# A change to a kernel

A Trainium2 kernel in Tile. Each change is traced through the code before it is run; then its result is given, and at the end why.

## The inputs

From the reference program:

~~~python
D_MODEL = 1024
BATCH = 1
SEQ = 512
DEPTH = 2
N_MIXERS = 3
HEAD_DIM = 64
DIFF_HEADS = D_MODEL // (2 * HEAD_DIM)
ATTN_QBLOCK = 128
DIL_HEADS = D_MODEL // HEAD_DIM
DIL_PATTERNS = ((128, 1), (512, 4), (2048, 16))
DIL_QBLOCK = 64
RWKV_HEADS = D_MODEL // HEAD_DIM
DECAY_LORA = 64
AAA_LORA = 64
GATE_LORA = 128
MEM_LEN = 256
XATT_HEADS = 4
D_FF = 2816
CONV_WIDTH = 3
ALPHA = (2 * DEPTH) ** 0.25
BETA = (8 * DEPTH) ** -0.25
LN_EPS = 1e-5
GN_EPS = 64e-5
NEG_INF = -1e30
N_A = len(range(0, DEPTH, N_MIXERS))
N_B = len(range(1, DEPTH, N_MIXERS))
N_C = len(range(2, DEPTH, N_MIXERS))
kernel_name = "hybrid_diff_dilated_rwkv7_encoder"
_drawn_inputs = setup_inputs
def setup_inputs(seed: int = 0) -> dict:
    key = jax.random.key(seed)
    keys = iter(jax.random.split(key, 48))
    D, F, H, N = D_MODEL, D_FF, RWKV_HEADS, HEAD_DIM
    G = len(DIL_PATTERNS)
    inv = D ** -0.5
    def normal(shape, scale):
        return jax.random.normal(next(keys), shape, jnp.float32) * scale
    def uniform(shape, lo, hi):
        return jax.random.uniform(next(keys), shape, jnp.float32, lo, hi)
    return {
        "x": normal((BATCH, SEQ, D), 1.0),
        "mem": normal((BATCH, MEM_LEN, D), 1.0),
        "diff_w_qkv": normal((N_A, D, 3 * D), inv),
        "diff_lambda": normal((N_A, 4, HEAD_DIM), 0.1),
        "diff_subln": 1.0 + normal((N_A, 2 * HEAD_DIM), 0.02),
        "diff_w_o": normal((N_A, D, D), inv * BETA),
        "dil_w_qkv": normal((N_B, D, G * 3 * D), inv),
        "dil_w_o": normal((N_B, D, D), inv * BETA),
        "rwkv_mu": uniform((N_C, 2, 6, D), 0.0, 1.0),
        "rwkv_w_rkv": normal((N_C, 3, D, D), inv),
        "rwkv_w0": uniform((N_C, 2, D), -5.0, 0.0),
        "rwkv_w1": normal((N_C, 2, D, DECAY_LORA), inv),
        "rwkv_w2": normal((N_C, 2, DECAY_LORA, D), 0.1 * DECAY_LORA ** -0.5),
        "rwkv_a0": normal((N_C, 2, D), 0.1),
        "rwkv_a1": normal((N_C, 2, D, AAA_LORA), inv),
        "rwkv_a2": normal((N_C, 2, AAA_LORA, D), 0.1 * AAA_LORA ** -0.5),
        "rwkv_g1": normal((N_C, 2, D, GATE_LORA), inv),
        "rwkv_g2": normal((N_C, 2, GATE_LORA, D), GATE_LORA ** -0.5),
        "rwkv_k_k": 0.85 + normal((N_C, 2, D), 0.02),
        "rwkv_k_a": 1.0 + normal((N_C, 2, D), 0.02),
        "rwkv_r_k": normal((N_C, H, N), 0.1),
        "rwkv_gn_g": 1.0 + normal((N_C, D), 0.02),
        "rwkv_gn_b": normal((N_C, D), 0.02),
        "rwkv_w_o": normal((N_C, D, D), inv * BETA),
        "xatt_w_q": normal((DEPTH, D, D), inv),
        "xatt_w_kv": normal((DEPTH, D, 2 * D), inv),
        "xatt_w_o": normal((DEPTH, D, D), inv * BETA),
        "ffn_w_in": normal((DEPTH, D, 2 * F), inv),
        "ffn_conv_w": normal((DEPTH, CONV_WIDTH, F), CONV_WIDTH ** -0.5),
        "ffn_conv_b": normal((DEPTH, F), 0.02),
        "ffn_w_out": normal((DEPTH, F, D), F ** -0.5 * BETA),
        "ln_g": 1.0 + normal((DEPTH, 3, D), 0.02),
        "ln_b": normal((DEPTH, 3, D), 0.02),
    }
def setup_inputs(seed=0):
    import zlib
    import numpy as np
    out = dict(_drawn_inputs(seed))
    spreads = {}
    factors = {'diff_lambda': 8.0, 'diff_subln': 22.925, 'ffn_conv_b': 8.0}
    for name, (base, spread) in spreads.items():
        noise = np.random.default_rng([zlib.crc32(name.encode()), seed]).standard_normal(out[name].shape)
        drawn = base * np.exp(spread * noise) if base else spread * noise
        out[name] = jnp.asarray(drawn.astype(out[name].dtype))
    for name, factor in factors.items():
        out[name] = (out[name] * factor).astype(out[name].dtype)
    return out
~~~

## The kernel

This version passes the check below. Parts that the changes do not touch are left out, as marked.

~~~python
from contextlib import ExitStack
import numpy as np
import concourse.bass as bass
import concourse.tile as tile
from concourse import mybir
from concourse._compat import with_exitstack
F32 = mybir.dt.float32
F32R = mybir.dt.float32r
BF16 = mybir.dt.bfloat16
AF = mybir.ActivationFunctionType
ALU = mybir.AluOpType
AX = mybir.AxisListType
D = 1024
SEQ = 512
MEM = 256
FF = 2816
NJ = FF // 128
DH = 8
LH = 16
XH = 4
ALPHA = 4.0 ** 0.25
EPS = 1e-5
NEG = -1e30
LOOK = 4
LEAD = 0.05
LEADF = 0.4
LEADX = 0.35
NORM = 7000
V1_AT = 2
LATER = -30
TURN0, TURNS, VALUES = 0.2, 0.2, 0.95
LAG = 2
UB = 3
# ... lines 34 to 45 stand in the diff
def _n_unit(w, u, half):
    return _kt(w[u * 256:(u + 1) * 256, half * 512:(half + 1) * 512])
def _nat_units(w):
    return [_n_unit(w, u, half) for half in range(2) for u in range(w.shape[0] // 256)]
def _out_units(w):
    nu = w.shape[0] // 256
    return [_n_unit(w, u, half) for u, half in _out_order(nu)]
def _out_order(nu):
    if nu > 4:
        return [(u, half) for u in range(nu) for half in range(2)]
    return [(0, 0), (1, 0), (0, 1), (1, 1), (2, 0), (2, 1), (3, 0), (3, 1)]
def _t_unit(w, c0):
    return _kt(w[:, c0:c0 + 128])
def _wall(i):
    u = []
    def cross(l):
        wq, wkv, wo = i["xatt_w_q"][l], i["xatt_w_kv"][l], i["xatt_w_o"][l]
        memT = i["mem"][0].T
        a = [_kt(memT[h * 512:(h + 1) * 512]) for h in range(2)]
        b = [_t_unit(wkv, m * 128) for m in range(8)]
        b += _nat_units(wkv[:, D:])
        b += [_t_unit(wq, m * 128) for m in range(8)]
        return a, b + _out_units(wo)
    def ffn(l):
        wi, wo = i["ffn_w_in"][l], i["ffn_w_out"][l]
        a = []
# ... lines 72 to 78 stand in the diff
        u += [_kt(xT[n * 256:(n + 1) * 256]), vu[n]]
    for h in range(DH):
        u += [_t_unit(w, h * 128), _t_unit(w, D + h * 128)]
        if h == V1_AT:
            u += vu[4:]
    a, b = cross(0)
# ... lines 85 to 118 stand in the diff
    PS = bass.MemoryType.PSUM
    const = ctx.enter_context(tc.tile_pool(name="const", bufs=1))
    acts = ctx.enter_context(tc.tile_pool(name="acts", bufs=2))
    wp = ctx.enter_context(tc.tile_pool(name="wp", bufs=6))
    st = ctx.enter_context(tc.tile_pool(name="st", bufs=4))
    dram = ctx.enter_context(tc.tile_pool(name="dram", bufs=1, space=bass.MemoryType.DRAM))
    pa = ctx.enter_context(tc.tile_pool(name="pa", bufs=2, space=PS))
    ctx.enter_context(tc.manual_schedule(engines={mybir.EngineType.PE}))
    ident = const.tile([128, 128], F32, name="ident")
    mhalf = const.tile([128, 4], F32, name="mhalf")
    nc.vector.memset(mhalf, -0.5)
    nc.scalar.copy(mhalf, mhalf)
    warm = wp.tile([128, 1024], BF16, tag="wlo", name="warm")[:, :512]
    nc.vector.memset(warm, 0.0)
    ps = pa.tile([128, 512], F32, tag="a", name="ps_a")
# ... lines 134 to 138 left out
    def fetch(n, parts=1, eng=nc.sync):
        raw = wp.tile([128, 1024], F32, tag="raw", name=f"raw{state['n']}", bufs=4)
        o = state["off"]
        src = wall[o:o + 128 * n].rearrange("(p n) -> p n", n=n)
        for c in range(parts):
            f = sl(c, n // parts)
            state["dma"] = eng.dma_start(raw[:, f], src[:, f])
# ... lines 146 to 149 left out
        hi = wp.tile([128, 1024], F32R, tag="whi", name=f"whi{state['n']}")
        lo = wp.tile([128, 1024], F32R, tag="wlo", name=f"wlo{state['n']}")
        return hi, lo
    def split(n):
        raw = fetch(n)
        hi, lo = halves()
        with tc.high_priority(offset=LATER):
            evac(raw[:, :n], hi[:, :n], lo[:, :n])
        return hi, lo
    def expect(*items):
        plan.extend(items)
    def pump(k):
        while plan and len(queue) < k:
            if callable(plan[0]):
                if not plan[0]():
                    break
                plan.pop(0)
            else:
                queue.append(split(plan.pop(0)))
    def unit():
        pump(1 + look["n"])
        return queue.pop(0)
    def evac(ps, hi, lo, scale=None):
        if scale is None:
            nc.scalar.copy(hi, ps)
            nc.vector.tensor_tensor(lo, ps, hi.bitcast(F32), op=ALU.subtract)
        else:
            nc.scalar.mul(hi, ps, scale)
            nc.vector.scalar_tensor_tensor(lo, ps, scale, hi.bitcast(F32), op0=ALU.mult, op1=ALU.subtract)
    pe = {"now": 0.0}
    due = []
    def tick(dt):
        pe["now"] += dt
        while due and due[0][0] <= pe["now"]:
            due.pop(0)[1]()
# ... lines 185 to 187 left out
    def mm3(ps, ah, al, bh, bl, start, stop):
        nc.tensor.matmul(ps, ah, bh, start=start, stop=False)
        nc.tensor.matmul(ps, ah, bl, start=False, stop=False)
        nc.tensor.matmul(ps, al, bh, start=False, stop=stop)
        n = 1
        for d in ps.shape[1:]:
            n *= d
        tick(max(3 * 216 * n // 512, 324))
    def bank(pool, tag):
        return pool.tile([128, 512], F32, tag=tag, name="ps_" + tag)
    def sl(k, n=128):
        return slice(k * n, k * n + n)
    def t_proj(ps, act, n=SEQ):
        xh, xl = act
        wh, wl = unit()
# ... lines 203 to 205 left out
    class Halves:
# ... lines 207 to 210 left out
        def half(self, hf):
            xh, xl = self.act
# ... lines 213 to 217 left out
        for _ in gen:
# ... lines 219 to 225 left out
    def weave(main, fills, lead):
        cur, spent = 0, 0.0
        for pos in main:
            while cur < min(int(pos), len(fills)):
                run(fills[cur][0])
                cur, spent = cur + 1, 0.0
            while cur < len(fills):
                gen, total = fills[cur][:2]
                goal = (pos + (fills[cur] + (lead,))[2] - cur) * total
                d = 0
                while spent < goal and d is not None:
                    d = next(gen, None)
                    spent += d or 0
                if d is not None:
                    break
                cur, spent = cur + 1, 0.0
        for fill in fills[cur:]:
            run(fill[0])
# ... lines 244 to 256 left out
    class OutNorm:
# ... lines 258 to 261 left out
        def part(self, u, q, hf):
            wh, wl = self.us[u, hf]
# ... lines 264 to 278 left out
        def finish(self, banks, first, res, last, turns, lead_in, rows=None):
            ln, nu = self.ln, self.nk // 2
            with ExitStack() as c:
                if rows is None:
                    tp = c.enter_context(tc.tile_pool(name=f"tail{ln}", bufs=1, reuse_waits="tile"))
# ... lines 284 to 327 left out
        def norm(self, q, xs, gb, dst, tmp, sq):
            sm = st.tile([128, 6], F32, name="sm6", tag="sm6")
# ... lines 330 to 345 left out
        def turn(self, q, n, xs, act, ps):
            tps = ps.rearrange("p (a b) -> p a b", b=128)
            for k in range(4):
                nc.tensor.transpose(tps[:, k, :], xs[:, sl(n * 4 + k)], ident)
            pe["now"] += 440
            d = (slice(None), sl(n, 4), sl(q))
            with tc.high_priority(offset=URGENT):
                evac(tps, act[0][d], act[1][d])
# ... lines 354 to 367 left out
    def mem_values(mt, kv, pz):
        mh, ml = mt
        for hf in range(2):
            pss = [bank(pz, "o") for q in range(2)]
            for u in range(4):
                wh, wl = unit()
# ... lines 374 to 380 left out
    def stack_q(ps, q0, q1, s0, s1):
        a, b = slice(0, 64), slice(64, 128)
        nc.scalar.mul(q0[a, :], ps[a, :], s0)
        nc.scalar.mul(q1[b, :], ps[b, :], s1)
        nc.vector.scalar_tensor_tensor(q0[b, :], ps[a, :], s0, q0[a, :].bitcast(F32), op0=ALU.mult, op1=ALU.subtract)
        nc.vector.scalar_tensor_tensor(q1[a, :], ps[b, :], s1, q1[b, :].bitcast(F32), op0=ALU.mult, op1=ALU.subtract)
    def stack_k(ps, k0, k1, kl):
        a, b = slice(0, 64), slice(64, 128)
        nc.scalar.copy(k0[a, :], ps[a, :])
        nc.scalar.copy(k1[b, :], ps[b, :])
        nc.vector.tensor_tensor(kl[a, :], ps[a, :], k0[a, :].bitcast(F32), op=ALU.subtract)
        nc.vector.tensor_tensor(kl[b, :], ps[b, :], k1[b, :].bitcast(F32), op=ALU.subtract)
        nc.scalar.copy(k0[b, :], ps[a, :])
        nc.scalar.copy(k1[a, :], ps[b, :])
    def stacked_scores(Ss, t, qs, ks, kl):
        for c, S in enumerate(Ss):
            nc.tensor.matmul(S, qs[c][:, t], ks[c], start=True, stop=False)
        for c, S in enumerate(Ss):
            h = sl(c, 64)
            nc.tensor.matmul(S, qs[c][h, t], kl[h, :], start=False, stop=True)
    def diff_attention(act, oT, pz, vp, ap, on_):
        V = vp.tile([128, 4, D], F32, name="V")
        tab = vp.tile([128, 896], F32, name="tabf")
# ... lines 404 to 408 left out
        def vproj0():
            pss = [bank(pa, "a") if q < 2 else bank(pz, "o") for q in range(4)]
            xh, xl = act
            for u in range(4):
                n = 1 if u else 2
                raws = fetch(1024, n), fetch(1024, n, nc.sync if u else nc.scalar)
                wh, wl = halves()
# ... lines 416 to 427 left out
        def vproj1():
            us = [unit() for _ in range(4)]
            for q in range(4):
                ps = bank(pa, "a")
                for k in range(8):
                    wh, wl = us[k // 2]
# ... lines 434 to 437 left out
        qk = {}
        def proj(h):
            sc = 0.125 * 2.0 ** (h + 1)
            ps = bank(pa, "a")
            yield from t_proj(ps, act)
            q = [ap.tile([128, 512], F32R, tag=f"q{c}", name="q") for c in range(2)]
            stack_q(ps, q[0], q[1], sc, sc)
            ps = bank(pa, "a")
            yield from t_proj(ps, act)
            k = [ap.tile([128, 512], F32R, tag=f"k{c}", name="k") for c in range(3)]
            stack_k(ps, *k)
            qk[h] = q, k[:2], k[2]
            if h == V1_AT:
                yield from vproj1()
        def scores(h, q):
            slope = 2.0 ** -(h + 1)
            es = []
            sm = st.tile([128, 2], F32, name="sm")
            Ss = [bank(pz, "s") for c in range(2)]
            stacked_scores(Ss, sl(q), *qk[h])
            for c, S in enumerate(Ss):
                u = ap.tile([128, 512], F32, tag=f"u{c}", name="u", bufs=UB if c == 0 else 2)
                m = st.tile([128, 1], F32, tag=f"m{c}", name="m")
                nc.vector.tensor_tensor_reduce(out=u, in0=S, in1=tab[:, (3 - q) * 128:(7 - q) * 128],
                                               scale=-slope, scalar=3.0e38, op0=ALU.add, op1=ALU.min, accum_out=m)
                nc.scalar.activation(u, u, AF.Exp, bias=m, scale=-1.0, accum_out=sm[:, c:c + 1])
                es.append(u)
            rc = st.tile([128, 3], F32, name="rc", bufs=6)
            nc.vector.reciprocal(rc[:, 0:2], sm)
            nc.vector.scalar_tensor_tensor(rc[:, 2:3], rc[:, 1:2], nlam, sm[:, 0:1], op0=ALU.mult, op1=ALU.mult)
            nc.vector.scalar_tensor_tensor(es[0], es[1], rc[:, 2:3], es[0], op0=ALU.mult, op1=ALU.add)
            return es[0], rc[:, 0:1]
        def turn(p):
            tp = bank(pz, "t").rearrange("p (a b) -> p a b", b=128)
            for k in range(4):
                nc.tensor.transpose(tp[:, k, :], p[:, sl(k)], ident)
            PT = ap.tile([128, 4, 128], F32, tag="PT", name="PT")
            nc.scalar.copy(PT, tp)
            return PT
        def values(h, q, PT, rc, on):
            o = bank(pz, "o")[:, :128]
            for k in range(4):
                nc.tensor.matmul(o, PT[:, k, :], V[:, k, sl(h)], start=k == 0, stop=k == 3)
            sq = ap.tile([128, 128], F32, tag="sq", name="sq")
            ss = st.tile([128, 2], F32, name="ss")
            nc.scalar.activation(sq, o, AF.Square, scale=rc, accum_out=ss[:, 0:1])
            nc.vector.tensor_scalar(ss[:, 1:2], ss[:, 0:1], 1.0 / 128, EPS, op0=ALU.mult, op1=ALU.add)
            rr = st.tile([128, 1], F32, name="rr")
            nc.gpsimd.tensor_tensor(rr, ss[:, 1:2], mhalf[:, 0:1], op=ALU.pow)
            nc.vector.tensor_tensor(rr, rr, rc, op=ALU.mult)
            nc.vector.scalar_tensor_tensor(on[:, q, :], o, rr, sub, op0=ALU.mult, op1=ALU.mult)
        def close(h, on):
            tp = bank(pz, "t")
            for q in range(4):
                nc.tensor.transpose(tp[:, sl(q)], on[:, q, :], ident)
            evac(tp, oT[0][:, h, :], oT[1][:, h, :])
        late = on_.early(1, lambda: [bank(pz, "s") for _ in range(2)])
        def main():
            n = 4 * DH
            P, PT, on = {}, {}, {}
            for i in range(n + LAG + 2):
                seg = min(i // 4, DH - 1)
                base = (i - 4 * seg) / (4.0 if seg < DH - 1 else LAG + 5.0)
                step = 1.0 / 12 if seg < DH - 1 else 1.0 / (3 * LAG + 15)
                yield seg + base
                if i < n:
                    P[i] = scores(i // 4, i % 4)
                else:
                    take(late, 1900)
                yield seg + base + step
                j = i - LAG
                if 0 <= j < n:
                    p, rc = P.pop(j)
                    PT[j] = turn(p), rc
                yield seg + base + 2 * step
                j = i - LAG - 1
                if 0 <= j < n:
                    if j % 4 == 0:
                        on[j // 4] = ap.tile([128, 4, 128], F32, tag="on", name="on")
                    values(j // 4, j % 4, *PT.pop(j), on[j // 4])
                j = i - LAG - 2
                if 0 <= j < n and j % 4 == 3:
                    close(j // 4, on.pop(j // 4))
        vproj0()
        with tc.issue_after(state["dma"].ins):
            nc.sync.dma_start(tab, tabf)
            nc.sync.dma_start(ident, eye)
            nc.sync.dma_start(sub, bass.AP(subln.tensor, subln.offset, [[0, 128], [1, 128]]))
            nc.sync.dma_start(lm, bass.AP(lam.tensor, lam.offset, [[0, 128], [64, 4], [1, 64]]))
        nc.vector.tensor_scalar_mul(sub, sub, 0.8)
        nc.vector.tensor_tensor(lp[:, 0, :], lm[:, 0, :], lm[:, 1, :], op=ALU.mult)
        nc.vector.tensor_tensor(lp[:, 1, :], lm[:, 2, :], lm[:, 3, :], op=ALU.mult)
        nc.vector.reduce_sum(ls[:, 0:2], lp, axis=AX.X)
        nc.scalar.activation(ls[:, 2:4], ls[:, 0:2], AF.Exp)
        nc.vector.scalar_tensor_tensor(nlam, ls[:, 3:4], -0.2, ls[:, 2:3], op0=ALU.add, op1=ALU.subtract)
        run(proj(0))
        weave(main(), [(proj(h + 1), 10368 * (3 if h + 1 == V1_AT else 1)) for h in range(DH - 1)]
# ... lines 535 to 560 stand in the diff
        psS, pt = pools()
        def proj(p):
            r = led if p == 0 else []
            for n in range(len(r), 6):
# ... lines 565 to 644 stand in the diff
    def cross_attention(act, kv, oT, pz, ap, on_):
        kh, kl, vh, vl = kv
        qs = {}
        def proj(h):
            qh = ap.tile([128, 2, 512], F32R, tag="xqh", name="xqh")
            ql = ap.tile([128, 2, 512], F32R, tag="xql", name="xql")
            for n in range(2):
                ps = bank(pa, "a")
                yield from t_proj(ps, act)
                evac(ps, qh[:, n, :], ql[:, n, :], 0.0625)
            qs[h] = qh, ql
        def scores(h, q):
            qh, ql = qs[h]
            t = sl(q)
            S = bank(pz, "s")[:, :MEM]
            for e in range(2):
                m = 2 * h + e
                mm3(S, qh[:, e, t], ql[:, e, t], kh[:, m, :], kl[:, m, :], e == 0, e == 1)
            mx = st.tile([128, 1], F32, tag="m", name="mx")
            nc.vector.reduce_max(mx, S, axis=AX.X, negate=True)
            e_ = ap.tile([128, MEM], F32, tag="e", name="e", bufs=4)
            sm = st.tile([128, 2], F32, name="sm")
            nc.scalar.activation(e_, S, AF.Exp, bias=mx, scale=1.0, accum_out=sm[:, 0:1])
            nc.vector.reciprocal(sm[:, 1:2], sm[:, 0:1])
            nc.vector.tensor_scalar_mul(e_, e_, sm[:, 1:2])
            return e_
        def values(h, PT):
            for e in range(2):
                o = bank(pz, "o")
                for k in range(2):
                    cc = slice(h * 256 + e * 128, h * 256 + e * 128 + 128)
                    mm3(o, vh[:, k, cc], vl[:, k, cc], PT[0][:, k, :], PT[1][:, k, :], k == 0, k == 1)
                evac(o, oT[0][:, 2 * h + e, :], oT[1][:, 2 * h + e, :])
        late = on_.early(1, lambda: [bank(pz, "s") for _ in range(2)])
        def main():
            n = 4 * XH
            es, tp, PT = {}, None, {}
            for i in range(n + 3):
                seg = min(i // 4, XH - 1)
                base = (i - 4 * seg) / (4.0 if seg < XH - 1 else 6.0)
                step = 1.0 / 8 if seg < XH - 1 else 1.0 / 12
                yield seg + base
                if i < n:
                    es[i] = scores(i // 4, i % 4)
                else:
                    take(late, 2000)
                yield seg + base + step
                j = i - 1
                if 0 <= j < n:
                    h, q = j // 4, j % 4
                    if q == 0:
                        PT[h] = [ap.tile([128, 2, 512], F32R, tag="PT" + x, name="PT" + x) for x in "hl"]
                    if q % 2 == 0:
                        tp = bank(pz, "t").rearrange("p (a b) -> p a b", b=256)
                    e_ = es.pop(j)
                    for k in range(2):
                        nc.tensor.transpose(tp[:, k, sl(q % 2)], e_[:, sl(k)], ident)
                    if q % 2 == 1:
                        f = sl(q // 2, 256)
                        evac(tp, PT[h][0][:, :, f], PT[h][1][:, :, f])
                j = i - 2
                if 0 <= j < n and j % 4 == 3:
                    values(j // 4, PT.pop(j // 4))
        run(proj(0))
        weave(main(), [(proj(h + 1), 10368) for h in range(XH - 1)]
              + [(on_.early(0, lambda: [bank(pa, "a") for _ in range(2)]), 7000, 0.4)], LEADX)
        run(late)
    def ffn(l, act, pz, hs, led):
        with ExitStack() as c:
            gp = c.enter_context(tc.tile_pool(name=f"gp{l}", bufs=2, reuse_waits="tile"))
            cw = gp.tile([128, NJ, 4], F32, name="cw", bufs=1)
            nc.scalar.dma_start(cw, conv[l])
# ... lines 717 to 728 stand in the diff
                hi, lo = hs(j)
                nc.scalar.copy(hi, h)
                nc.vector.tensor_tensor(lo, h, hi.bitcast(F32), op=ALU.subtract)
            led.half(1)
            pss = led.pss
            tail(0, pss[0], pss[1])
            tail(1, pss[2], pss[3])
            for j in range(2, NJ):
                pg, pv = bank(pa, "a"), bank(pz, "o")
                run(t_proj(pg, act))
                run(t_proj(pv, act))
                tail(j, pg, pv)
    def others(name):
        return tc.tile_pool(name=name, bufs=2, space=PS, reuse_waits="tile")
    act = new_act("x")
    res = xin
    mems = [{}, {}]
    U = [1024] * 8
    for l in range(2):
        if l == 0:
# ... lines 749 to 755 stand in the diff
        mt_kv = mems[l]
        oT = new_act(f"o{l}")
        o_ = oT
        on = OutNorm(3 * l, 8, lambda k, o_=o_: (o_[0][:, k, :], o_[1][:, k, :]))
        with ExitStack() as cz:
            c2, c3 = ExitStack(), ExitStack()
            def memory():
                kvp = c2.enter_context(tc.tile_pool(name=f"kv{l}", bufs=1, reuse_waits="tile"))
                kv = [kvp.tile([128, 8, MEM] if n < 2 else [128, 2, D], F32R, name=f"kv{n}") for n in range(4)]
                mp = c3.enter_context(tc.tile_pool(name=f"mp{l}", bufs=1, reuse_waits="tile"))
                mt_kv["mt"] = [mp.tile([128, 8, MEM], F32R, name="m" + x) for x in "hl"]
                return kv
            if l == 0:
                pz = cz.enter_context(others("pz0"))
                with ExitStack() as c:
                    vp = c.enter_context(tc.tile_pool(name="vp0", bufs=1, reuse_waits="tile"))
                    ap = c.enter_context(tc.tile_pool(name="ap0", bufs=2, reuse_waits="tile"))
                    diff_attention(act, oT, pz, vp, ap, on)
                kv = memory()
                act, res, _ = on.finish(lambda q: [bank(pz, "t" if q == 2 else "o") for _ in range(2)],
                                        [(((0, 0), (1, 0)), (2, 3))], res, False,
                                        lambda q: (pa, "a") if q == 0 else (pz, "s"),
                                        lambda a: mem_keys(mt_kv["mt"], kv, range(3)))
            else:
# ... lines 780 to 786 stand in the diff
                        two, pt = dil_attention(act, oT, pools, vp, ap, on, led)
                    kv = memory()
                    act, res, _ = on.finish(lambda q: two() if q == 2 else [bank(pt, "t") for _ in range(2)],
                                            [(((0, 0), (1, 0)), (2, 3))], res, False,
                                            lambda q: two if q else (pa, "a"),
                                            lambda a: mem_keys(mt_kv["mt"], kv, range(3)))
                pz = cz.enter_context(others("pz1"))
            with c3:
                mem_keys(mt_kv["mt"], kv, range(3, 8))
                mem_values(mt_kv["mt"], kv, pz)
            oT = new_act(f"c{l}")
            o2 = oT
            on = OutNorm(3 * l + 1, 8, lambda k, o_=o2: (o_[0][:, k, :], o_[1][:, k, :]))
            with ExitStack() as c:
                ap = c.enter_context(tc.tile_pool(name=f"xa{l}", bufs=2, reuse_waits="tile"))
                cross_attention(act, kv, oT, pz, ap, on)
            act, res, led = on.finish(lambda q: [bank(pz, "t" if q == 2 else "o") for _ in range(2)],
                                      [(((0, 0), (1, 0)), (2, 3))], res, False,
                                      lambda q: (pa, "a") if q == 0 else (pz, "s"),
                                      lambda a: Halves([bank(pa, "a"), bank(pz, "o"), bank(pa, "a"), bank(pz, "o")], a))
            c2.close()
            with ExitStack() as c:
                fp = c.enter_context(tc.tile_pool(name=f"ff{l}", bufs=1, reuse_waits="tile"))
# ... lines 810 to 814 left out
                where = [(pa, "a"), (pz, "s"), (pz, "t"), (pz, "o")]
                first = [(us, qs) for us in [((0, 0), (0, 1), (1, 0), (1, 1))] for qs in ((1, 2), (0, 3))]
                first += [(((u, 0), (u, 1)), (1, 2, 0, 3)) for u in range(2, 8)]
                act, res, led = OutNorm(3 * l + 2, NJ, hs).finish(
                    lambda q: [bank(*where[q]) for _ in range(2)], first, res, l == 1,
                    lambda q: where[q] if q < 2 else (pz, "s"),
                    lambda a: Halves([bank(pa, "a"), bank(pa, "a"), bank(pz, "t"), bank(pz, "t")], a) if a else None,
                    lambda n, dt=F32: fp.tile([128, D], dt, tag=f"g{n}", name="row"))
            if l == 0:
                cpz = cz.pop_all()
def kernel(**inputs):
    import concourse.bacc as _bacc
    import concourse.tile as _tile
    from concourse import mybir as _mybir
    from concourse.bass_utils import run_bass_kernel_spmd as _run
    i = {k: np.asarray(v) for k, v in inputs.items()}
    tabf, tabd, eye = _tables()
# ... lines 832 to 838 stand in the diff
        "lngb": np.stack([i["ln_g"].reshape(6, D), i["ln_b"].reshape(6, D)], axis=1),
        "tabf": tabf,
        "tabd": tabd,
        "eye": eye,
    }
    nc = _bacc.Bacc("TRN2", target_bir_lowering=False, num_devices=1)
    arrays, args = {}, []
    for name, a in ins.items():
        a = np.ascontiguousarray(a)
        arrays[f"in_{name}_dram"] = a
        args.append(nc.dram_tensor(f"in_{name}_dram", a.shape, _mybir.dt.from_np(a.dtype), kind="ExternalInput").ap())
    args.append(nc.dram_tensor("out_0_dram", (SEQ, D), F32, kind="ExternalOutput").ap())
# ... lines 851 to 854 stand in the diff
~~~

## The check

Each version is built for the chip and then run in the instruction-level simulator with its race detector on. The run must end, and the outputs must be finite and agree with the reference within bounds. A version can fail by a data race, a semaphore race, a deadlock, NaN or inf, wrong values, a read of memory that it has not written, or a refusal by the build. The simulator fills memory that was never written with NaN and refuses most reads of bytes that still belong to an earlier tile. Tile gives a tile its slot at its first write; tiles of one tag take their slots in the order in which the code first writes them, while other ready work may be reordered; a deadlock over slots is found when the kernel is built.

## Change 1, to the kernel above

~~~diff
--- before.py
+++ after.py
@@ -34,12 +34,7 @@
 URGENT = 400
 WARM = 8
 PUMP = (0, 1, 2, 4)
-def _perm(a):
-    n = a.shape[-1]
-    return a.reshape(32, 4, 4, n).transpose(2, 1, 0, 3).reshape(SEQ, n)
-def _unperm(a):
-    n = a.shape[-1]
-    return a.reshape(4, 4, 32, n).transpose(2, 1, 0, 3).reshape(SEQ, n)
+V_PLAN = {0: ((1, 0), (0, 0)), 2: ((1, 1),), 3: ((0, 1),), 4: ((1, 2),), 6: ((1, 3),)}
 def _kt(a):
     k, n = a.shape
     return a.reshape(k // 128, 128, n).transpose(1, 0, 2).reshape(128, -1)
@@ -72,7 +67,7 @@
         for j in range(NJ):
             a += [_t_unit(wi, j * 128), _t_unit(wi, FF + j * 128)]
         return a + _out_units(wo)
-    xT = _perm(i["x"][0]).T
+    xT = i["x"][0].T
     w = i["diff_w_qkv"][0]
     vu = _nat_units(w[:, 2 * D:])
     for n in range(4):
@@ -85,34 +80,34 @@
     o = _out_units(i["diff_w_o"][0])
     u += o + a + b + ffn(0)
     w = i["dil_w_qkv"][0]
+    def qk(p):
+        return [_t_unit(w, (3 * g + s) * D + p * 128) for g in range(3) for s in range(2)]
+    def wide(cols):
+        v = np.concatenate([w[:, c:c + n] for c, n in cols], axis=1)
+        return [_kt(v[n * 256:(n + 1) * 256]) for n in range(4)]
     for p in range(LH // 2):
-        for g in range(3):
-            for s in range(2):
-                u.append(_t_unit(w, (3 * g + s) * D + p * 128))
-        v = np.concatenate([w[:, (3 * g + 2) * D + p * 128:(3 * g + 2) * D + (p + 1) * 128]
-                            for g in range(3)], axis=1)
-        u += [_kt(v[n * 256:(n + 1) * 256]) for n in range(4)]
+        u += qk(p)
+        for kind, n in V_PLAN.get(p, ()):
+            if kind == 0:
+                u += wide([(2 * D + n * 512, 512)])
+            else:
+                u += wide([((3 * g + 2) * D + (2 * n + j) * 128, 128) for j in range(2) for g in (1, 2)])
     a, b = cross(1)
     o = _out_units(i["dil_w_o"][0])
     u += o + a + b + ffn(1)
     return np.concatenate([np.ascontiguousarray(a).ravel() for a in u])
 def _tables():
-    p = np.arange(SEQ)
-    r, s, w = p // 128, (p // 32) % 4, p % 32
-    t = 16 * w + 4 * s + r
-    s1, w1 = s[:128], w[:128]
-    dt = 16 * (w1[:, None] - w1[None]) + 4 * (s1[:, None] - s1[None])
-    full = np.concatenate([-np.abs(dt - dr) for dr in range(-3, 4)], axis=1)
-    dil = np.zeros((128, 4, 768), np.float32)
-    uu = 4 * w1 + s1
-    for q in range(4):
-        d0 = np.abs(t[q * 128:(q + 1) * 128, None] - t[None])
-        dil[:, q, :512] = np.where(d0 <= 64, -d0, NEG)
-        d1 = np.abs(uu[:, None] - uu[None])
-        dil[:, q, 512:640] = np.where(d1 <= 64, -4 * d1, NEG)
-        d2 = np.abs(w1[:, None] - w1[None])
-        dil[:, q, 640:] = np.where(s1[:, None] == s1[None], -16 * d2, NEG)
-    return full.astype(np.float32), dil.astype(np.float32).reshape(128, -1), np.eye(128, dtype=np.float32)
+    p, j = np.arange(128)[:, None], np.arange(896)[None]
+    full = -np.abs(p + 384 - j)
+    k = np.arange(256)[None]
+    inner = np.abs(64 + p - k)
+    last = np.where((p < 64) & (k >= 128), np.abs(p + 192 - k), 9999)
+    edge = np.where((p >= 64) & (k < 128), np.abs(p - 64 - k), last)
+    near = [np.where(d <= 64, -d, NEG) for d in (inner, edge)]
+    d = np.abs(p - np.arange(128)[None])
+    far = [np.where(d <= 64, -4 * d, NEG), np.where(d % 4 == 0, -4 * d, NEG)]
+    dil = np.concatenate(near + far, axis=1)
+    return full.astype(np.float32), dil.astype(np.float32), np.eye(128, dtype=np.float32)
 @with_exitstack
 def encoder(ctx: ExitStack, tc: tile.TileContext, wall, xin, lam, subln, conv, lngb, tabf, tabd, eye, out):
     nc = tc.nc
@@ -535,26 +530,28 @@
               + [(on_.early(0, lambda: [bank(pa, "a") for _ in range(2)]), 7776)], LEADF)
         run(late)
     def dil_attention(act, oT, pools, vp, ap, on_, led):
-        tab = vp.tile([128, 4, 768], F32, name="tabd")
-        nc.scalar.dma_start(tab.rearrange("p a b -> p (a b)"), tabd)
+        tab = vp.tile([128, 768], F32, name="tabd")
+        nc.scalar.dma_start(tab, tabd)
         NP = LH // 2
-        qkv = {}
+        qk, v0, v12, st0, st12, O = {}, {}, {}, {}, {}, {}
+        def keys(x, b):
+            return x[:, b:b + 2, :] if b < 3 else x[:, ::3, :]
+        def classes(x):
+            return x.rearrange("p (k r) -> p r k", r=4)
         def place(p, g, s, ps):
             sc = [0.125 * 2.0 ** ((2 * p + c + 1) / 2.0) for c in range(2)]
-            if g == 0 and s == 0:
-                q = [ap.tile([128, 512], F32R, tag=f"q{c}", name="q") for c in range(2)]
-                stack_q(ps, q[0], q[1], sc[0], sc[1])
-                return q
-            if g == 0:
-                k = [ap.tile([128, 512], F32R, tag=f"k{c}", name="k") for c in range(3)]
-                stack_k(ps, *k)
-                return k
-            f = ap.tile([128, 512], F32, tag=f"f{g}{s}", name="f")
+            f = ap.tile([128, 4, 128], F32, tag=f"f{g}{s}", name="f")
             if s == 0:
                 for c in range(2):
-                    nc.scalar.mul(f[sl(c, 64), :], ps[sl(c, 64), :], sc[c])
+                    h = sl(c, 64)
+                    if g:
+                        nc.scalar.mul(f[h], classes(ps)[h], sc[c])
+                        continue
+                    flat = f.rearrange("p a b -> p (a b)")
+                    nc.scalar.mul(flat[h, 0:448], ps[h, 64:512], sc[c])
+                    nc.scalar.mul(flat[h, 448:512], ps[h, 0:64], sc[c])
             else:
-                nc.vector.tensor_copy(f, ps)
+                nc.vector.tensor_copy(f, classes(ps) if g else ps.rearrange("p (a b) -> p a b", b=128))
             return f
         led.half(1)
         led = [place(0, n // 2, n % 2, ps) for n, ps in enumerate(led.pss)]
@@ -565,80 +562,136 @@
                 ps = bank(pa, "a")
                 yield from t_proj(ps, act)
                 r.append(place(p, n // 2, n % 2, ps))
-            us = [unit() for _ in range(4)]
-            V = ap.tile([128, 4, 384], F32, tag="V", name="V")
-            for q in range(4):
-                ps = bank(pa, "a")[:, :384]
-                for k in range(8):
-                    wh, wl = us[k // 2]
-                    w = sl(k % 2, 384)
-                    mm3(ps, act[0][:, k, sl(q)], act[1][:, k, sl(q)], wh[:, w], wl[:, w], k == 0, k == 7)
-                    yield 486
-                (nc.scalar.copy if q % 2 else nc.vector.tensor_copy)(V[:, q, :], ps)
-            qkv[p] = r, V
-        def scores(p, q):
-            (q0, k0, q1, k1, q2, k2), V = qkv[p]
-            t = sl(q)
-            Ss = [psS.tile([128, 1024], F32, tag="s", name="S") for c in range(2)]
-            stacked_scores([S[:, :512] for S in Ss], t, q0, k0[:2], k0[2])
-            for q_, k_, f in ((q1, k1, slice(512, 640)), (q2, k2, slice(640, 768))):
-                for c, S in enumerate(Ss):
-                    b = sl(c, 64)
-                    nc.tensor.matmul(S[:, f], q_[b, t], k_[b, t], start=True, stop=True)
+            qk[p] = r
+            for kind, n in V_PLAN.get(p, ()):
+                us = [unit() for _ in range(4)]
+                Vs = (v12 if kind else v0)[n] = []
+                for q in range(4):
+                    ps = bank(pa, "a")
+                    for k in range(8):
+                        wh, wl = us[k // 2]
+                        w = sl(k % 2, 512)
+                        xh, xl = ((classes(x[:, k, :])[:, q, :] if kind else x[:, k, sl(q)]) for x in act)
+                        mm3(ps, xh, xl, wh[:, w], wl[:, w], k == 0, k == 7)
+                        yield 648
+                    V = ap.tile([128, 512], F32, tag=f"V{kind}", name="V", bufs=6)
+                    (nc.scalar.copy if q % 2 else nc.vector.tensor_copy)(V, ps)
+                    Vs.append(V)
+        def scores(p, v):
+            (q0, k0, q1, k1, q2, k2) = qk[p]
+            if v == 0:
+                st0[p] = ap.tile([128, 4, 4], F32, tag="st0", name="st0")
+                st12[p] = ap.tile([128, 4, 4], F32, tag="st12", name="st12")
+            bs = 2 * v, 2 * v + 1
+            Ss = {(b, c): psS.tile([128, 512], F32, tag="s", name="S") for b in bs for c in range(2)}
+            for b in bs:
+                for q_, k_, f in ((q0, keys(k0, b), slice(0, 256)), (q1, k1[:, b, :], slice(256, 384)),
+                                  (q2, k2[:, b, :], slice(384, 512))):
+                    for c in range(2):
+                        h = sl(c, 64)
+                        nc.tensor.matmul(Ss[b, c][:, f], q_[h, b, :], k_[h], start=True, stop=True)
             us = []
-            for c, S in enumerate(Ss):
-                u = ap.tile([128, 768], F32, tag="u", name="u", bufs=3)
-                m = st.tile([128, 1], F32, tag="m", name="m")
+            for (b, c), S in Ss.items():
+                u = ap.tile([128, 512], F32, tag="u", name="u", bufs=4)
                 slope = 2.0 ** (-(2 * p + c + 1) / 2.0)
-                nc.vector.tensor_tensor_reduce(out=u, in0=S[:, :768], in1=tab[:, q, :], scale=-slope,
-                                               scalar=3.0e38, op0=ALU.add, op1=ALU.min, accum_out=m)
-                sm = st.tile([128, 2], F32, name="sm")
-                nc.scalar.activation(u, u, AF.Exp, bias=m, scale=-1.0, accum_out=sm[:, 0:1])
-                nc.vector.reciprocal(sm[:, 1:2], sm[:, 0:1])
-                nc.vector.tensor_scalar_mul(u, u, sm[:, 1:2])
+                for n, s in enumerate((st0[p], st12[p])):
+                    f = sl(n, 256)
+                    t = tab[:, 512:768] if n else tab[:, sl(b // 3, 256)]
+                    m = s[:, b, 2 * c:2 * c + 1]
+                    nc.vector.tensor_tensor_reduce(out=u[:, f], in0=S[:, f], in1=t, scale=-slope,
+                                                   scalar=3.0e38, op0=ALU.add, op1=ALU.min, accum_out=m)
+                    nc.scalar.activation(u[:, f], u[:, f], AF.Exp, bias=m, scale=-1.0,
+                                         accum_out=s[:, b, 2 * c + 1:2 * c + 2])
                 us.append(u)
+            if v == 1:
+                O[p] = [ap.tile([128, 512], F32, tag=f"O{n}", name="O", bufs=1) for n in range(2)], factors(p)
             return us
-        def turn(u, PT, n):
-            tp = bank(pt, "t")[:, :384].rearrange("p (a b) -> p a b", b=128)
-            for k in range(3):
-                nc.tensor.transpose(tp[:, k, :], u[:, sl(3 * n + k)], ident)
-            (nc.scalar.copy if n else nc.vector.tensor_copy)(PT[:, sl(n, 3), :], tp)
-        def values(p, q, PTs):
-            V = qkv[p][1]
-            o = bank(pt, "t")[:, :128]
-            for n in range(6):
-                for c in range(2):
-                    vt = n if n < 4 else q
-                    vc = (0 if n < 4 else n - 3) * 128 + c * 64
-                    nc.tensor.matmul(o[sl(c, 64), :], V[:, vt, vc:vc + 64], PTs[c][:, n, :],
-                                     start=n == 0, stop=n == 5)
-            evac(o, oT[0][:, p, sl(q)], oT[1][:, p, sl(q)])
+        def factors(p):
+            eng = nc.gpsimd
+            sd = dram.tile([SEQ, 4], F32, name=f"sd{p}")
+            fd = dram.tile([2, 2, SEQ], F32, name=f"fd{p}")
+            a, b = st0.pop(p), st12.pop(p)
+            eng.dma_start(sd[64:448, :].rearrange("(b p) k -> p b k", p=128), a[:, 0:3, :])
+            eng.dma_start(sd[448:512, :], a[0:64, 3, :])
+            eng.dma_start(sd[0:64, :], a[64:128, 3, :])
+            x = ap.tile([128, 4, 4], F32, tag="x0", name="x0")
+            eng.dma_start(x, sd.rearrange("(k r) c -> k r c", r=4))
+            ms = [t.rearrange("p r (c k) -> p k c r", k=2) for t in (x, b)]
+            w = ap.tile([128, 2, 2, 4], F32, tag="w0", name="w0")
+            e = ap.tile([128, 2, 2, 4], F32, tag="w1", name="w1")
+            z = ap.tile([128, 2, 4], F32, tag="w2", name="w2")
+            nc.vector.tensor_tensor(z, ms[0][:, 0], ms[1][:, 0], op=ALU.min)
+            for n in range(2):
+                nc.vector.tensor_tensor(w[:, :, n], z, ms[n][:, 0], op=ALU.subtract)
+            nc.scalar.activation(e, w, AF.Exp)
+            for n in range(2):
+                nc.vector.tensor_tensor(w[:, :, n], e[:, :, n], ms[n][:, 1], op=ALU.mult)
+            nc.vector.tensor_tensor(z, w[:, :, 0], w[:, :, 1], op=ALU.add)
+            nc.vector.reciprocal(z, z)
+            for n in range(2):
+                nc.vector.tensor_tensor(w[:, :, n], e[:, :, n], z, op=ALU.mult)
+            eng.dma_start(fd.rearrange("c s (k r) -> k c s r", r=4), w)
+            F = ap.tile([128, 2, 512], F32, tag="F", name="F", bufs=1)
+            for c in range(2):
+                f = fd[c]
+                eng.dma_start(F[sl(c, 64)], bass.AP(f.tensor, f.offset, [[0, 64], [SEQ, 2], [1, SEQ]]))
+            return F
+        def turn(u, n):
+            tp = bank(pt, "t").rearrange("p (a b) -> p a b", b=128)
+            for k in range(4):
+                nc.tensor.transpose(tp[:, k, :], u[:, sl(k)], ident)
+            PT = ap.tile([128, 4, 128], F32, tag="PT", name="PT", bufs=4)
+            (nc.scalar.copy if n % 2 else nc.vector.tensor_copy)(PT, tp)
+            return PT
+        def values(p, v, PTs):
+            o = bank(pt, "t")
+            for x in range(2):
+                b = 2 * v + x
+                for n in range(4):
+                    for c in range(2):
+                        if n < 2:
+                            V = v0[p // 4][b + n if b < 3 else 3 * n][:, (p % 4) * 128 + c * 64:]
+                        else:
+                            V = v12[p // 2][b][:, (p % 2) * 256 + (n - 2) * 128 + c * 64:]
+                        nc.tensor.matmul(o[sl(c, 64), sl(2 * (n // 2) + x)], V[:, :64], PTs[2 * x + c][:, n, :],
+                                         start=n % 2 == 0, stop=n % 2 == 1)
+            (o0, o12), F = O[p]
+            if v == 0:
+                nc.scalar.copy(o0[:, 64:320], o[:, 0:256])
+            else:
+                nc.scalar.copy(o0[:, 320:512], o[:, 0:192])
+                nc.scalar.copy(o0[:, 0:64], o[:, 192:256])
+            nc.vector.tensor_copy(classes(o12)[:, sl(v, 2), :], o[:, 256:512].rearrange("p (r k) -> p r k", r=2))
+            if v == 1:
+                nc.vector.tensor_tensor(o0, o0, F[:, 0], op=ALU.mult)
+                nc.vector.tensor_tensor(o12, o12, F[:, 1], op=ALU.mult)
+                nc.vector.tensor_tensor(o0, o0, o12, op=ALU.add)
+                evac(o0, oT[0][:, p, :], oT[1][:, p, :])
         def two_banks():
-            ps = psS.tile([128, 1024], F32, tag="s", name="S")
-            return ps[:, :512], ps[:, 512:]
+            return [psS.tile([128, 512], F32, tag="s", name="S") for _ in range(2)]
         late = on_.early(1, two_banks)
         def main():
-            n = 4 * NP
+            n = 2 * NP
             us = {}
             for i in range(n + 1):
-                seg, step = (i // 4, 1 / 4.0) if i < n - 4 else (NP - 1, 1 / 5.0)
-                pos = seg + (i - 4 * seg) * step
+                seg, step = (i // 2, 1 / 2.0) if i < n - 2 else (NP - 1, 1 / 3.0)
+                pos = seg + (i - 2 * seg) * step
                 yield pos
                 if i < n:
-                    us[i] = scores(i // 4, i % 4)
+                    us[i] = scores(i // 2, i % 2)
                 else:
                     take(late, 1300)
                 if i > 0:
-                    PTs = [ap.tile([128, 6, 128], F32, tag="PT", name="PT", bufs=3) for c in range(2)]
+                    PTs = []
                     for k in range(4):
                         yield pos + (TURN0 + TURNS * k) * step
-                        turn(us[i - 1][k // 2], PTs[k // 2], k % 2)
+                        PTs.append(turn(us[i - 1][k], k))
                     yield pos + VALUES * step
                     if i == n:
                         take(late, 1300)
-                    values((i - 1) // 4, (i - 1) % 4, PTs)
+                    values((i - 1) // 2, (i - 1) % 2, PTs)
         run(proj(0))
-        weave(main(), [(proj(p + 1), 46656) for p in range(NP - 1)]
+        weave(main(), [(proj(p + 1), 6 * 5184 + 20736 * len(V_PLAN.get(p + 1, ()))) for p in range(NP - 1)]
               + [(on_.early(0, lambda: [bank(pa, "a") for _ in range(2)]), 7776, 0.0)], LEAD)
         run(late)
         return two_banks, pt
@@ -717,12 +770,8 @@
             def tail(j, pg, pv):
                 g = gp.tile([128, 512], F32, tag="g", name="g")
                 nc.scalar.activation(g, pg, AF.Identity, bias=cw[:, j, 3:4], scale=cw[:, j, 1:2])
-                for w, dst, src in ((2, (0, 384), 128), (2, (384, 480), 32), (2, (480, 511), 1),
-                                    (0, (128, 512), 0), (0, (32, 128), 384), (0, (1, 32), 480)):
-                    n = dst[1] - dst[0]
-                    d = g[:, dst[0]:dst[1]]
-                    nc.vector.scalar_tensor_tensor(d, pg[:, src:src + n], cw[:, j, w:w + 1], d,
-                                                   op0=ALU.mult, op1=ALU.add)
+                for w, d, n in ((2, g[:, 0:511], pg[:, 1:512]), (0, g[:, 1:512], pg[:, 0:511])):
+                    nc.vector.scalar_tensor_tensor(d, n, cw[:, j, w:w + 1], d, op0=ALU.mult, op1=ALU.add)
                 nc.scalar.activation(g, g, AF.Gelu)
                 h = gp.tile([128, 512], F32, tag="h", name="h")
                 nc.vector.tensor_tensor(h, g, pv, op=ALU.mult)
@@ -749,7 +798,7 @@
             expect(*U, *U, *([1024] * 4))
         else:
             for p in range(LH // 2):
-                expect(*([1024] * 6 + [768] * 4))
+                expect(*([1024] * (6 + 4 * len(V_PLAN.get(p, ())))))
         expect(*U, lambda m=mems[l]: mem_load(m.get("mt")))
         expect(*U, *U, *U, *U, *([1024] * (3 * NJ)))
     for l in range(2):
@@ -780,7 +829,8 @@
                 with ExitStack() as cp:
                     def pools():
                         cpz.close()
-                        return cp.enter_context(others("psS")), cp.enter_context(others("pt"))
+                        psS = cp.enter_context(tc.tile_pool(name="psS", bufs=4, space=PS, reuse_waits="tile"))
+                        return psS, cp.enter_context(others("pt"))
                     with ExitStack() as c:
                         vp = c.enter_context(tc.tile_pool(name="vp1", bufs=1, reuse_waits="tile"))
                         ap = c.enter_context(tc.tile_pool(name="ap1", bufs=2, reuse_waits="tile"))
@@ -832,7 +882,7 @@
     cw = np.concatenate([i["ffn_conv_w"], i["ffn_conv_b"][:, None]], axis=1)
     ins = {
         "wall": _wall(i),
-        "x": _perm(i["x"][0]),
+        "x": i["x"][0],
         "lam": i["diff_lambda"][0],
         "subln": i["diff_subln"],
         "conv": cw.reshape(2, 4, NJ, 128).transpose(0, 3, 2, 1),
@@ -851,4 +901,4 @@
     with _tile.TileContext(nc) as tc:
         encoder(tc, *args)
     r = _run(nc, [arrays], core_ids=[0])
-    return np.ascontiguousarray(_unperm(r.results[0]["out_0_dram"])).reshape(1, SEQ, D)
+    return np.ascontiguousarray(r.results[0]["out_0_dram"]).reshape(1, SEQ, D)
~~~

### Trace

1. The hunks, in order.
 - `_perm`/`_unperm` go, `V_PLAN` comes; `x`, `xT` and the result are in natural order.
 - `_wall`: six q/k units per pair, then per `V_PLAN` four 256x512 units for each entry.
 - `_tables`: `full` is [128, 896], `dil` is [128, 768].
 - `dil_attention`, `place`: tags `f00`..`f21`, [128,4,128], two slots each.
 - `proj`: V tiles [128,512], tags `V0` and `V1`, `bufs=6`, through `pa` "a".
 - `scores`: four one-bank `S` tiles, `u` with `bufs=4`, `st0`, `st12`.
 - `factors`: DRAM tiles `sd`, `fd`; tags `x0`, `w0`..`w2`, `F`.
 - `turn`, `values`, `two_banks`, `main`, `weave` total: the loop is two steps per pair.
 - Conv `tail`: two shifts replace six. `expect`: new counts. `pools`: `psS` has four one-bank slots.

2. Weight stream. For p=0, `_wall` gives 6 units, then kind 1 n=0 (4), then kind 0 n=0 (4): 14. `expect` gives `6 + 4 * 2` = 14 of 1024 columns. A wide unit is 256 rows by 512 columns, which `_kt` makes 2*512 = 1024 per partition. The code takes six q/k units (for p=0 four of them already for `led`, two in `proj`) and then four per entry in the same `V_PLAN` order. For p=1 it is 6 and 6. The stream agrees.

3. Tables and layout. The query blocks of g=0 start at token 64: `flat[h, 0:448]` takes `ps[h, 64:512]` and the rest wraps. For b=0 the queries are 64+p and the keys 0..255, as `inner` has it. For b=3, p<64 is token 448+p; key tiles `x[:, ::3, :]` are 0 and 3, and k>=128 is token 384+(k-128). The distance is p+192-k, as `last` writes. For p>=64 the token is p-64 against tile 0, as `edge` writes. Closed.

4. PSUM and space. `psS` 4, `pt` 2, `pa` 2 make eight banks; `cpz.close()` precedes the new pools. For SBUF the old `vp1`+`ap1` held 12+20+16+12+9+9 = 78 KiB; the new hold tab 3, f 24, V 24, u 8, PT 8, O 4, F 4 = 75 KiB plus small tags of under 2 KiB. No growth.

5. `u` has four slots and `scores` writes four, before `turn` of the previous four. Does that block? `scores(i)` matmuls write `S` banks whose readers belong to step i-1. The Vector reduction of step i waits for a `u` slot; PE goes on to `turn(us[i - 1][k], k)`, which needs only old `u` tiles and a `pt` bank. Its copy is other ready work and may go first. Only PE is held to program order by `manual_schedule(engines={mybir.EngineType.PE})`. Closed.

6. PSUM accumulation in `values`: for one column slice n=0 starts for c=0 (partitions 0-63) and c=1 (64-127), and n=1 stops both before the next slice starts. The two c groups lie in different quadrants, and the Trainium skill's PSUM page says a first matmul clears bits only in the quadrants it writes, leaving finished data. Closed.

7. `V0` lifetime. Question: how many `V0` tiles live at once? `v0[0]` (four tiles, made in `proj(0)`) serves `p // 4 == 0`, so pairs 0 to 3. `v0[1]` (four tiles) is made in `proj(3)`, as `V_PLAN` has `3: ((0, 1),)`. The last readers of `v0[0]` are in pair 3:
 - `values(3, 0)`, b=0 and 1, reads tiles 0, 1, 2;
 - `values(3, 1)`, b=2 reads 2, 3 and b=3 reads `3 * n`, so 0 and 3.
 
 Tile 1 is free only after `values(3, 0)`, tiles 0, 2 and 3 only after `values(3, 1)`.

8. When are these issued? In `main`, `values((i - 1) // 2, (i - 1) % 2, PTs)` gives `values(3, 0)` at i=7, after pos 3.5+0.475 = 3.975, and `values(3, 1)` at i=8, after pos 4.475. `weave` runs `while cur < min(int(pos), len(fills))`: fill index 2 is `proj(3)`, so all of it is issued before `main` resumes at pos 3. Index 3, `proj(4)`, is all issued before `main` resumes at pos 4, hence before `values(3, 1)`. Even at pos 3.0 the goal for `proj(4)` is 0.05*(31104+20736) = 2592, so its first matmuls precede `scores(3, 0)`.

9. Slots by hand. `proj(3)` q=0 and q=1 take the fifth and sixth `V0` slots. The q=2 copy into V needs a seventh; none is free before `values(3, 0)`. Its source `ps` keeps one of the two `pa` "a" banks. The q=3 matmuls fill the other bank, and that copy needs an eighth slot. Now both "a" banks are held by unevacuated V results.
 - PE then meets the first matmul of `proj(4)`, into `ps = bank(pa, "a")`: it waits for a bank.
 - That bank waits for the q=2 copy.
 - The copy waits for a `V0` release.
 - The release waits for `values(3, 0)`, behind that matmul on PE.
 
 This is a cycle. Reordering of Scalar and Vector work cannot break it, since the PE order is fixed.

10. Could a spare bank help? `pa` is `bufs=2` with tag "a" for all `proj` work; `pt` and `psS` are other pools. Could the slot come before the copy? Tile gives it at first write, which is the copy itself. Neither opens the cycle.

11. `V1` shows the same pattern earlier. `v12[1]` is made in `proj(2)` while `v12[0]` serves pairs 0 and 1; its tiles 0 and 1 are last read by `values(1, 0)` at i=3, after the yield at 1.975. At that yield the goal for `proj(2)` is 1.025 of its total, so it ends; `cur` becomes 2 and the goal for `proj(3)` is 0.025*51840 = 1296 > 0, so `proj(3)` starts before `values(1, 0)`. The q=2 and q=3 copies of `proj(2)` wait for the slots of `v12[0][0]` and `v12[0][1]` and hold both "a" banks; `proj(3)`'s first matmul waits for one. The body of `t_proj` is partly left out, but the old total, 46656 = 6*5184 + 32*486, fixes its cost at 5184, so the sum is exact. This cycle may well be met first; step 9 does not depend on this accounting.

12. Remaining places. In `factors`, `sd` rows 64..447, 448..511 and 0..63 are all written before `x` reads them; `fd` is fully written before `F`. The GpSimd queue's DMAs touch DRAM and SBUF only. The `F` source has a zero step, a broadcast read, which is allowed. `O` and `F` with `bufs=1` are last read in `values(p, 1)`; the next pair's first writes sit at or after `scores(p + 1, 1)`, later in the code. The conv shifts write 0:511 from 1:512 and 1:512 from 0:511, with one PSUM input each. All these close.

13. Weighing. Values, layout and space agree. Six slots for eight simultaneously live V tiles, with two "a" banks stuck behind them, give a slot cycle on every schedule, at `proj(3)`/`proj(4)` at the latest and probably at `proj(2)`/`proj(3)`. Forecast: deadlock, found when the kernel is built.

Verdict before the run: it deadlocks (chance of passing: 4 in 100).

### Result

The version deadlocked.

~~~text
DeadlockException: Deadlock detected!
Tile V_8072 (needed by I-8073, InstTensorCopy from kernel.py::578) is waiting for a slot of tag 'V1' of pool 'ap1' (bufs=6); all of that tag's slots are held by V_7027, V_7054, V_7081, V_7108, V_8004, V_8038.
Tile ps_a_8108 (needed by I-8115, InstMatmult from kernel.py::184) is waiting for a slot of tag 'a' of pool 'pa' (bufs=2); all of that tag's slots are held by ps_a_8040, ps_a_8074.
Tile whi173_8244 (needed by I-8246, InstTensorCopy from kernel.py::169) is waiting for a slot of tag 'whi' of pool 'wp' (bufs=6); all of that tag's slots are held by whi167_7950, whi168_7956, whi169_7962, whi170_7968, whi171_8111, whi172_8204.
Tile raw176_8483 (needed by I-8484, InstDMACopy from kernel.py::140) is waiting for a slot of tag 'raw' of pool 'wp' (bufs=4); all of that tag's slots are held by raw172_8242, raw173_8283, raw174_8323, raw175_8364.
If the tiles on a line above must be live at the same time, raise bufs= for their tag or give some of them another tag.
  line 901, in kernel: with _tile.TileContext(nc) as tc:
~~~

## Trying a fix

Step 11 found it: `V_8072`, the q=2 copy of `proj(2)`, waits on tag `V1`, while `ps_a_8108`, in `proj(3)`, waits on `ps_a_8040` and `ps_a_8074`. The values tiles must come after the releasing `values`; step 9's `V0` needs the same.

~~~diff
--- before.py
+++ after.py
@@ -35,5 +35,5 @@
 WARM = 8
 PUMP = (0, 1, 2, 4)
-V_PLAN = {0: ((1, 0), (0, 0)), 2: ((1, 1),), 3: ((0, 1),), 4: ((1, 2),), 6: ((1, 3),)}
+V_PLAN = {0: ((1, 0), (0, 0)), 2: ((1, 1),), 4: ((1, 2), (0, 1)), 6: ((1, 3),)}
 def _kt(a):
     k, n = a.shape
@@ -558,4 +558,6 @@
         psS, pt = pools()
         def proj(p):
+            if p > 1:
+                yield from vproj(p - 1)
             r = led if p == 0 else []
             for n in range(len(r), 6):
@@ -564,4 +566,7 @@
                 r.append(place(p, n // 2, n % 2, ps))
             qk[p] = r
+            if p == 0:
+                yield from vproj(0)
+        def vproj(p):
             for kind, n in V_PLAN.get(p, ()):
                 us = [unit() for _ in range(4)]
@@ -692,5 +697,5 @@
                     values((i - 1) // 2, (i - 1) % 2, PTs)
         run(proj(0))
-        weave(main(), [(proj(p + 1), 6 * 5184 + 20736 * len(V_PLAN.get(p + 1, ()))) for p in range(NP - 1)]
+        weave(main(), [(proj(p + 1), 6 * 5184 + (20736 * len(V_PLAN.get(p, ())) if p else 0)) for p in range(NP - 1)]
               + [(on_.early(0, lambda: [bank(pa, "a") for _ in range(2)]), 7776, 0.0)], LEAD)
         run(late)
~~~

`v12[1]` now starts `proj(3)`: its q=2 copy, at 15552, follows `values(1, 0)`. In `proj(5)` the total is 72576; at 4.475 the goal is 38102, past the `V0` q=2 copy (36288, slot freed by `values(3, 0)`) but before q=3's (41472). All values tiles precede their readers at .975. Unit order follows `V_PLAN`, and space is unchanged. The main risk is a hidden fault in the `fd` and `sd` exchange or in left-out lines. Chance of passing: 73 in 100.

The patched version passed the check.

The run confirms that the build orders every slot and that the values agree in the simulator; the patched version was not run on a chip. The patch cures the fault: each copy into a later V tile now stands after the `values` call that frees the slot it needs, though the first matmuls of a set may still stand before that call. It gives up part of the change's early lead, since V for pairs 2, 4 and 6 is now made during those pairs' steps. The `V0` move was not tested alone.

## Why change 1 failed

The check's rule decides it: a tile takes its slot at its first write, here the copy out of PSUM, and waits there until a slot's last reader is placed. PE keeps program order, so that reader must not stand behind a matmul that needs the copy's bank. Before the change each pair had one V tile of two slots, and its first copy came after six projections, past the last `values` of the pair two before it, whose slot it took.

On a chip. The build stops while the instructions are being ordered, so no program exists and nothing reaches a chip.

The trace in hindsight. Step 11 decided it, and its numbers recount: 1.5+0.95*0.5 = 1.975, and 0.025*51840 = 1296.

Step 11 rested partly on left-out `t_proj` lines, but inferred the 5184 from the old total. The message bears out the order that follows from it, though it does not show the number. The result settles its "may well be met first".

Steps 7 to 9 named a second fault, the same cycle for `V0` at `proj(3)`/`proj(4)`. It was not run, since the build stopped earlier. The patched version does not have it: `v0[1]` is made after `v12[2]` in `proj(5)`, late enough for its q=2 and q=3 copies to find released slots with `bufs=6` kept.

To carry over. When a change makes a set of tiles serve several loop trips while the next set is produced early, count the tiles of one tag live together against its `bufs`, then check whether the blocked evacuations hold PSUM banks that the in-order PE needs before it reaches the last reader.
